# A change to a kernel

A Trainium2 kernel in Tile for eight cores. Each change is traced through the code before it is run; then its result is given, and at the end why.

## The inputs

From the reference program:

~~~python
D_MODEL = 1024
BATCH = 1
SEQ = 256
DEPTH = 2
CTX_LEN = 256
GRID_W = 64
ROPE_BASE = 10000.0
NORM_EPS = 1e-6
LN_EPS = 1e-5
NEG_INF = -1e30
N_MOD = 9
FFN_RES = 0.5
D_FF = 2816
A_HEADS = 8
A_KV_HEADS = 2
A_HEAD_DIM = 64
A_WINDOW = 128
A_BLOCK = 128
B_CH = 512
B_KERNEL = 31
A_Q_W = A_HEADS * A_HEAD_DIM
A_KV_W = A_KV_HEADS * A_HEAD_DIM
AB_IN_W = A_Q_W + 2 * A_KV_W + 2 * B_CH
AB_OUT_W = A_Q_W + B_CH
C_HEADS = 8
C_Q_LORA = 256
C_KV_LORA = 256
C_NOPE = 128
C_ROPE = 64
C_V = 128
C_BLOCK = 128
kernel_name = "hybrid_prefix_dit_macaron_block"
_drawn_inputs = setup_float32
def setup_float32(seed: int = 0) -> dict:
    key = jax.random.key(0)
    ks = jax.random.split(key, 32)
    f32 = jnp.float32
    n_even = (DEPTH + 1) // 2
    n_odd = DEPTH // 2
    def w(k, shape, fan_in, gain=1.0):
        return jax.random.normal(k, shape, f32) * (gain * fan_in ** -0.5)
    def ones_noise(k, shape):
        return 1.0 + 0.02 * jax.random.normal(k, shape, f32)
    def small(k, shape):
        return 0.02 * jax.random.normal(k, shape, f32)
    return {
        "x": jax.random.normal(ks[0], (BATCH, SEQ, D_MODEL), f32),
        "c": jax.random.normal(ks[1], (BATCH, D_MODEL), f32),
        "ctx": jax.random.normal(ks[2], (BATCH, CTX_LEN, D_MODEL), f32),
        "c_ctx": jax.random.normal(ks[3], (D_MODEL,), f32),
        "w_mod": w(ks[4], (DEPTH, D_MODEL, N_MOD * D_MODEL), D_MODEL, 0.5),
        "b_mod": small(ks[5], (DEPTH, N_MOD * D_MODEL)),
        "g_norm": ones_noise(ks[6], (DEPTH, 3, D_MODEL)),
        "ffn_w_in": w(ks[7], (DEPTH, 2, D_MODEL, 2 * D_FF), D_MODEL),
        "ffn_w_out": w(ks[8], (DEPTH, 2, D_FF, D_MODEL), D_FF),
        "ab_w_in": w(ks[9], (n_even, D_MODEL, AB_IN_W), D_MODEL),
        "a_sink": 0.5 * jax.random.normal(ks[10], (n_even, A_HEADS), f32),
        "b_w_dw": w(ks[11], (n_even, B_KERNEL, B_CH), B_KERNEL),
        "b_b_dw": small(ks[12], (n_even, B_CH)),
        "b_ln_g": ones_noise(ks[13], (n_even, B_CH)),
        "b_ln_b": small(ks[14], (n_even, B_CH)),
        "ab_w_out": w(ks[15], (n_even, AB_OUT_W, D_MODEL), AB_OUT_W),
        "c_w_dq": w(ks[16], (n_odd, D_MODEL, C_Q_LORA), D_MODEL),
        "c_g_q": ones_noise(ks[17], (n_odd, C_Q_LORA)),
        "c_w_uq": w(ks[18], (n_odd, C_Q_LORA, C_HEADS * (C_NOPE + C_ROPE)), C_Q_LORA),
        "c_w_dkv": w(ks[19], (n_odd, D_MODEL, C_KV_LORA + C_ROPE), D_MODEL),
        "c_g_kv": ones_noise(ks[20], (n_odd, C_KV_LORA)),
        "c_w_uk": w(ks[21], (n_odd, C_KV_LORA, C_HEADS * C_NOPE), C_KV_LORA),
        "c_w_uv": w(ks[22], (n_odd, C_KV_LORA, C_HEADS * C_V), C_KV_LORA),
        "c_w_o": w(ks[23], (n_odd, C_HEADS * C_V, D_MODEL), C_HEADS * C_V),
        "g_final": ones_noise(ks[24], (D_MODEL,)),
    }
def setup_float32(seed=0):
    import zlib
    import numpy as np
    out = dict(_drawn_inputs(seed))
    spreads = {}
    factors = {'b_mod': 2.697,
     'g_norm': 8.0,
     'a_sink': 8.0,
     'b_b_dw': 28.725,
     'b_ln_g': 37.213,
     'b_ln_b': 41.964,
     'c_g_q': 8.0,
     'c_g_kv': 22.354,
     'g_final': 23.341}
    for name, (base, spread) in spreads.items():
        noise = np.random.default_rng([zlib.crc32(name.encode()), seed]).standard_normal(out[name].shape)
        drawn = base * np.exp(spread * noise) if base else spread * noise
        out[name] = __import__('jax').numpy.asarray(drawn.astype(out[name].dtype))
    for name, factor in factors.items():
        out[name] = (out[name] * factor).astype(out[name].dtype)
    return out
def setup_inputs():
    return {k: jnp.asarray(v).astype(jnp.bfloat16) for k, v in setup_float32(0).items()}
~~~

## The kernel

This version passes the check below. Parts that the changes do not touch are left out, as marked.

~~~python
from contextlib import ExitStack
import ml_dtypes
import numpy as np
import concourse.bass as bass
from concourse import mybir
BF = mybir.dt.bfloat16
F16 = mybir.dt.float16
F32 = mybir.dt.float32
ALU = mybir.AluOpType
ACT = mybir.ActivationFunctionType
AX = mybir.AxisListType
GROUPS = [list(range(8))]
SHARD = ("core_a", "core_b", "hbm")
FF = 352
FFC = [(0, 128), (128, 128), (256, 96)]
ACTS = 0.125
XS = 0.0625
def input_shard_spec():
    return {
        "ffn_w_out": (None, None, SHARD, None),
        "a_sink": (None, SHARD),
        "b_w_dw": (None, None, SHARD),
# ... lines 23 to 30 left out
def rope_np():
    t = np.arange(256)
    inv = 10000.0 ** (-np.arange(0, 32, 2, dtype=np.float32) / 32)
    ar = (t // 64).astype(np.float32)[:, None] * inv
    ac = (t % 64).astype(np.float32)[:, None] * inv
    ang = np.concatenate([ar, ar, ac, ac], axis=-1).astype(np.float32)
    return np.cos(ang).astype(np.float32), np.sin(ang).astype(np.float32)
def rot_np(n):
    m = np.zeros((n, n), np.float32)
    for b in range(0, n, 32):
        for i in range(16):
            m[b + 16 + i, b + i] = -1.0
            m[b + i, b + 16 + i] = 1.0
    return m
class Clock:
    def __init__(self):
        self.free = {e: 0.0 for e in ("T", "V", "A", "P", "D")}
        self.writes, self.reads, self.slots, self.born = {}, {}, {}, {}
        self.duty, self.row = {}, -1
    @staticmethod
    def span(ap):
        (pitch, _), *rest = ap.ap
        off = ap.offset % pitch if isinstance(ap.offset, int) and pitch else 0
        return off, off + sum((n - 1) * abs(st) for st, n in rest) + 1
    def ready(self, ap, eng):
        lo, hi = self.span(ap)
        t = self.born.get(ap.name, 0.0)
        for a, b, f, e in self.writes.get(ap.name, ()):
            if a < hi and lo < b:
                hop = 0 if e == eng == "T" else 125 if e == eng else 200 if e == "T" else 0 if e == "D" else 150
                t = max(t, f + hop)
        return t
# ... lines 63 to 82 left out
    def arrive(self, ap, t):
        lo, hi = self.span(ap)
        self.writes.setdefault(ap.name, []).append((lo, hi, t, "D"))
    def heat(self, busy):
        w = int(self.free["T"] // 3413)
        self.duty[w] = self.duty.get(w, 0.0) + busy
        return 1.0 if self.duty.get(w - 1, 0.0) > 1260 else 1.63
    def bank(self, tag, n, name):
        q = self.slots.setdefault(tag, [])
        if len(q) >= n:
            old = q[-n]
            t = max([f for _, _, f, _ in self.writes.get(old, ())] + list(self.reads.get(old, {}).values()) + [0.0])
            self.born[name] = t + 150
        q.append(name)
class Timed:
    def __init__(self, eng, key, clock, last):
        self.eng, self.key, self.clock, self.last = eng, key, clock, last
    def __getattr__(self, op):
# ... lines 101 to 134 left out
def kernel(tc, ins, outs):
    nc = tc.nc
    st = ExitStack()
    wp = st.enter_context(tc.sbuf_pool(name="wp", bufs=1))
    sb = st.enter_context(tc.sbuf_pool(name="sb", bufs=1))
    ps = st.enter_context(tc.psum_pool(name="ps", bufs=1))
    clk = Clock()
    last = {}
    V, A, P, T = (Timed(e, k, clk, last) for e, k in ((nc.vector, "V"), (nc.scalar, "A"), (nc.gpsimd, "P"), (nc.tensor, "T")))
    def bank(tag, dt=F32):
        n = {"w": 4, "ms": 3, "fill": 1}[tag]
        t = ps.tile([128, 512 if dt == F32 else 1024], dt, name="b_" + tag, tag=tag, bufs=n)
        clk.bank(tag, n, t[:].name)
        return t
    pid = nc.sync.partition_id()
    loaded = [1200.0]
    def dma(out, in_, eng=None, small=False):
        i = (eng or nc.sync).dma_start(out=out, in_=in_)
        if out.name in tiles:
            n = 1
            for d in out.shape:
                n *= d
            run = out.ap[-1][1] * (4 if "32" in str(out.dtype) else 2)
            loaded[0] += max(10 if small else 50, n * (4 if "32" in str(out.dtype) else 2) / (350 if run >= 512 else 180))
            clk.arrive(out, loaded[0] + 1900)
        return i
    class Known:
        def __contains__(self, name):
            return True
    tiles = Known()
# ... lines 165 to 172 left out
    cs_d = nc.inline_tensor(
        np.stack([np.tile(cosn.T, (2, 1)), np.tile(sinn.T, (2, 1))], 1).astype(np.float32), "c_cs")
# ... lines 175 to 178 left out
    def after(inst, earlier, why):
        tc.add_manual_dep(inst, earlier, mybir.DependencyInfo(mybir.DependencyClass.Sync, mybir.DependencyReason.DATA),
                          reason=why)
    def raw(i):
        return getattr(i, "inst", getattr(i, "ins", i))
    def load(out, in_, key):
        pending.append((key, out, in_))
    def issue(gate=None):
        key, out, in_ = pending.pop(0)
        t = loaded[0]
        i = raw(dma(out=out, in_=in_))
        if gate is not None:
            after(i, gate.name, "load pacing")
        if all(k != key for k, _, _ in pending):
            arrived.add(key)
            flags.add(("loaded", key))
        return loaded[0] - t
    def need(key):
        while key not in arrived:
            issue()
    def adma(out, in_):
        return dma(out, in_, nc.scalar, small=True)
    cc16 = wp.tile([16, 128], BF, name="cc16")
# ... lines 202 to 204 left out
    for s in ("h", "x"):
        xin[s] = sb.tile([128, 2, 1024], BF, name="xin_" + s, tag="yb_" + s)
    def load_xin(s, a):
        src = ins["ctx" if s == "h" else "x"][0].rearrange("(a p) d -> p a d", p=128)
        dma(out=xin[s][:, a], in_=src[:, a])
    load_xin("h", 0)
    load_xin("h", 1)
    ident = wp.tile([128, 128], BF, name="ident")
    adma(out=ident[:], in_=ident_d[:])
    wm = ins["w_mod"]
    wm0a = wp.tile([128, 8, 256], BF, name="wm0a")
    dma(out=wm0a[:], in_=wm[0].rearrange("(k p) n -> p k n", p=128)[:, :, bass.ds(pid * 256, 256)])
    bm0 = wp.tile([1, 256], BF, name="bm0")
    dma(out=bm0[:], in_=ins["b_mod"][0:1, bass.ds(pid * 256, 256)])
    sma = wp.tile([48, 128], BF, name="sma")
    adma(out=sma[:], in_=ins["g_norm"][:].rearrange("l n (c p) -> (l n c) p", p=128))
    wi, wo = {}, {}
    def alloc_ffn(l, j):
        wi[l, j] = wp.tile([128, 8, 2, FF], BF, name=f"wi{l}{j}", tag="wi00" if l + j in (0, 2) else f"wi{l}{j}")
        wo[l, j] = wp.tile([128, 3, 1024], BF, name=f"wo{l}{j}", tag="wo00" if l + j in (0, 2) else f"wo{l}{j}")
    def load_ffn_in(l, j):
        src = ins["ffn_w_in"][l, j].rearrange("(k p) (g n) -> p k g n", p=128, g=2)
        for g in range(2):
            for k in range(0, 8, 4):
                load(wi[l, j][:, k:k + 4, g], src[:, k:k + 4, g, bass.ds(pid * FF, FF)], ("wi", l, j))
    def load_ffn_out(l, j):
        src = ins["ffn_w_out"][l, j]
        load(wo[l, j][:, 0:2], src[0:256].rearrange("(k p) n -> p k n", p=128), ("wo", l, j))
        load(wo[l, j][0:96, 2], src[256:352], ("wo", l, j))
    alloc_ffn(0, 0)
    load_ffn_in(0, 0)
    for _ in range(3):
        issue()
    for a in range(2):
        load(xin["x"][:, a], ins["x"][0].rearrange("(a p) d -> p a d", p=128)[:, a], "xin_x")
    load_ffn_out(0, 0)
    wm0b = wp.tile([128, 8, 896], BF, name="wm0b", tag="big")
    srcm = wm[0].rearrange("(k p) n -> p k n", p=128)
    for k in range(0, 8, 2):
        load(wm0b[:, k:k + 2], srcm[:, k:k + 2, bass.ds(pid * 896 + 2048, 896)], "wm0b")
    bm0b = wp.tile([1, 896], BF, name="bm0b")
    load(bm0b[:], ins["b_mod"][0:1, bass.ds(pid * 896 + 2048, 896)], "wm0b")
    xown = {}
    for s, nm in (("h", "ctx"), ("x", "x")):
        xown[s] = wp.tile([32, 1024], BF, name="xown_" + s)
        load(xown[s][:], ins[nm][0, bass.ds(pid * 32, 32), :], "xown")
    smb = wp.tile([128, 128], BF, name="smb")
    P.memset(smb[:], 0.0)
# ... lines 253 to 258 left out
    sink = wp.tile([128, 1], BF, name="sink")
    load(sink[:], ins["a_sink"][:].broadcast_to([128, 1]), "smb")
    bdw = wp.tile([1, 64], BF, name="bdw")
    load(bdw[:], ins["b_b_dw"][:], "smb")
    fold = wp.tile([128, 2, 32], BF, name="fold")
    load(fold[:], fold_d[:], "smb")
    perm = wp.tile([128, 128], BF, name="perm")
    load(perm[:], perm_d[:], "wab")
    wab = wp.tile([128, 8, 320], BF, name="wab")
    srcab = ins["ab_w_in"][0].rearrange("(k p) n -> p k n", p=128)
    kv = pid // 4
    for i, off in enumerate((pid * 64, kv * 64 + 512, pid * 64 + 768, pid * 64 + 1280, kv * 64 + 640)):
        load(wab[:, :, i * 64:(i + 1) * 64], srcab[:, :, bass.ds(off, 64)], "wab")
    cs = wp.tile([128, 2, 256], F32, name="cs")
    load(cs[:], cs_d[:], "wab")
    mask = wp.tile([128, 2, 256], BF, name="mask")
    load(mask[:], mask_d[:].rearrange("(a p) k -> p a k", p=128), "wab")
    wabo = wp.tile([128, 1024], BF, name="wabo")
    load(wabo[0:64], ins["ab_w_out"][0, bass.ds(pid * 64, 64), :], "wabo")
    load(wabo[64:128], ins["ab_w_out"][0, bass.ds(pid * 64 + 512, 64), :], "wabo")
    wm1 = wp.tile([128, 8, 1152], BF, name="wm1")
    srcm1 = wm[1].rearrange("(k p) n -> p k n", p=128)
    for k in range(8):
        load(wm1[:, k], srcm1[:, k, bass.ds(pid * 1152, 1152)], "wm1")
    bm1 = wp.tile([1, 1152], BF, name="bm1")
    load(bm1[:], ins["b_mod"][1:2, bass.ds(pid * 1152, 1152)], "wm1")
    alloc_ffn(0, 1)
    load_ffn_in(0, 1)
    load_ffn_out(0, 1)
    alloc_ffn(1, 0)
    load_ffn_in(1, 0)
    load_ffn_out(1, 0)
    wdd = wp.tile([128, 8, 576], BF, name="wdd", tag="wdd")
# ... lines 292 to 294 left out
    wuq = wp.tile([128, 2, 192], BF, name="wuq")
    load(wuq[:], ins["c_w_uq"][0].rearrange("(k p) n -> p k n", p=128), "wu")
    wuk = wp.tile([128, 2, 128], BF, name="wuk")
    load(wuk[:], ins["c_w_uk"][0].rearrange("(k p) n -> p k n", p=128), "wu")
    wuv = wp.tile([128, 2, 128], BF, name="wuv")
    load(wuv[:], ins["c_w_uv"][0].rearrange("(k p) n -> p k n", p=128), "wu")
    wco = wp.tile([128, 1024], BF, name="wco")
    load(wco[:], ins["c_w_o"][0], "wco")
    st.enter_context(tc.manual_schedule(engines={mybir.EngineType.PE, mybir.EngineType.Activation, mybir.EngineType.DVE}))
    id16 = wp.tile([128, 128], F16, name="id16")
    V.tensor_copy(id16[:], ident[:])
    idf = wp.tile([32, 32], F32, name="idf")
    V.tensor_copy(idf[:], ident[0:32, 0:32])
    onesb = wp.tile([128, 1], BF, name="onesb")
    P.memset(onesb[:], 1.0)
    mhalf = wp.tile([128, 4], F32, name="mhalf")
    P.memset(mhalf[:], -0.5)
    onerow = wp.tile([1, 128], BF, name="onerow")
    P.memset(onerow[:], 1.0)
    brow = wp.tile([1, 4], BF, name="brow")
    P.memset(brow[:], 0.0)
    P.memset(brow[:, 0:2], 1.0)
    def tanh_half(out, in_):
        A.activation(out, in_, ACT.Tanh, scale=0.5)
    cps = bank("ms", BF)
    T.transpose(cps[:, 0:16], cc16[:], ident[0:16, 0:16])
    cth = wp.tile([128, 16], F32, name="cth")
    tanh_half(cth[:], cps[:, 0:16])
    csl = wp.tile([128, 16], F32, name="csl")
    V.scalar_tensor_tensor(csl[:], cth[:], 1.0, cps[:, 0:16], op0=ALU.add, op1=ALU.mult)
    V.tensor_scalar(csl[:], csl[:], 0.5, None, op0=ALU.mult)
    cst = wp.tile([128, 8, 4], F16, name="cst")
    csv = csl[:].rearrange("p (s k) -> p k s", s=2)
    V.tensor_copy(cst[:, :, 0:2], csv)
    V.tensor_tensor(cst[:, :, 2:4], csv, cst[:, :, 0:2], op=ALU.subtract)
    def collective(dst, src, stream, repeat=None, rearrange=None):
        with tc.collective(replica_groups=GROUPS, shared_outs=[dst], sems=1, stream=stream) as cc:
            (recv,) = cc.sems
            view = src
            if rearrange is not None:
                view = src.rearrange_multi_partition("(h l) S f -> h l S f", l=16)
            inc = cc.remote_dma_broadcast_einops(dst, view, remote_sem=recv, repeat=repeat, rearrange=rearrange)
            cc.wait_inc(recv, inc, acquire=[dst])
        n = 1
        for d in src.shape:
            n *= d
        n *= (4 if "32" in str(src.dtype) else 2) * (8 if repeat else 1)
        clk.arrive(dst, max(clk.ready(src, "D"), clk.free["P"]) + 570 + max(100, n / 360) + 570)
    me = {}
    def mod_piece(wt, bt, ncol, name, rest, then=None):
# ... lines 345 to 353 left out
        mhi = sb.tile([128, nb, 2], F32, name="mh_" + name)
        V.tensor_copy(mhi[:], tv[:, :, 0:2])
        mine = sb.tile([128, nb, 2], F32, name="mm_" + name)
        V.tensor_tensor(mine[:], mhi[:], tv[:, :, 2:4], op=ALU.add)
        every = wp.tile([128, 8, 2 * nb], F32, name="me_" + name)
        collective(every[:], mine[:].rearrange("p b s -> p (b s)"), "m", repeat="R p f -> S p R f")
        me[name] = every[:].rearrange("p r (b s) -> p (r b) s", s=2)
        if then is not None:
            then()
        yield C, every[:]
    smt = wp.tile([128, 48], F32, name="smt")
    smtb = wp.tile([128, 128], F32, name="smtb")
    def gcol(l, n):
        return smt[:, (l * 3 + n) * 8:(l * 3 + n) * 8 + 8]
    SI = {"x": 0, "h": 1}
    Am, Bm, B16 = {}, {}, {}
    def set_mods(l, n, shift, scale):
        t = wp.tile([128, 8, 2], F32, name=f"A{l}{n}")
        V.scalar_tensor_tensor(t[:], scale, 1.0, gcol(l, n).unsqueeze(2).broadcast_to([128, 8, 2]),
                               op0=ALU.add, op1=ALU.mult)
        Am[l, n] = t
        Bm[l, n] = shift
        if (l, n) != (0, 0):
            V.tensor_scalar(t[:], t[:], XS, None, op0=ALU.mult)
            B16[l, n] = wp.tile([128, 8, 2], F16, name=f"B{l}{n}")
            V.tensor_copy(B16[l, n][:], shift)
    biasw = {}
    def ffn_shift(l, j, n):
        yield "wait", ("A", l, n)
        yield "wait", ("loaded", ("wi", l, j))
        w = wi[l, j]
        yield C, w[:], B16[l, n][:]
        pb = bank("ms")
        for c, (o, m) in enumerate(FFC):
            for g in range(2):
                i = 4 * c + 2 * g
                for k in range(8):
                    T.matmul(pb[0:m, i:i + 2], lhsT=w[:, k, g, o:o + m], rhs=B16[l, n][:, k], start=(k == 0), stop=(k == 7))
            yield
        t = wp.tile([128, 3, 2, 2], F32, name=f"bw{l}{j}")
        biasw[l, j] = t
        P.memset(t[:], 0.0)
        V.tensor_copy(t[:, 0:2].rearrange("p c g s -> p (c g s)"), pb[:, 0:8])
        V.tensor_copy(t[0:96, 2].rearrange("p g s -> p (g s)"), pb[0:96, 8:12])
        V.tensor_scalar(t[:, :, 1], t[:, :, 1], ACTS, None, op0=ALU.mult)
        flags.add(("shift", l, j))
    bab = wp.tile([128, 2, 2], F32, name="bab")
    bvb = wp.tile([128, 2, 64], F32, name="bvb")
    bhalf = wp.tile([128, 2], F32, name="bhalf")
    bdd = wp.tile([128, 5, 2], F32, name="bdd")
    DD = [(0, 128), (128, 128), (320, 128), (448, 128), (256, 64)]
    def shifts():
# ... lines 406 to 408 left out
        yield C, wab[:], b[:]
        pb = bank("ms")
        for i in range(2):
            for k in range(8):
                T.matmul(pb[:, 2 * i:2 * i + 2], lhsT=wab[:, k, 128 * i:128 * i + 128], rhs=b[:, k], start=(k == 0), stop=(k == 7))
        for i in range(2):
            for k in range(8):
                T.matmul(pb[:, 64 * i + 64:64 * i + 128], lhsT=b[:, k, i:i + 1].broadcast_to([128, 128]), rhs=wab[:, k, 256:320],
                         start=(k == 0), stop=(k == 7))
        V.tensor_copy(bab[:].rearrange("p i s -> p (i s)"), pb[:, 0:4])
        V.tensor_copy(bvb[:].rearrange("p i d -> p (i d)"), pb[:, 64:192])
        V.tensor_scalar(bhalf[:], bab[:, 1], 0.5, None, op0=ALU.mult)
        flags.add(("shift", "ab"))
# ... lines 422 to 427 left out
        yield C, wdd[:], b[:]
        pb = bank("ms")
        for i, (o, m) in enumerate(DD):
            for k in range(8):
                T.matmul(pb[0:m, 2 * i:2 * i + 2], lhsT=wdd[:, k, o:o + m], rhs=b[:, k], start=(k == 0), stop=(k == 7))
        V.tensor_copy(bdd[:, 0:4].rearrange("p i s -> p (i s)"), pb[:, 0:8])
        V.tensor_copy(bdd[0:64, 4], pb[0:64, 8:10])
        flags.add(("shift", "dd"))
        yield
# ... lines 437 to 439 left out
    def set_gate(l, n, ap, mult):
        t = wp.tile([128, 8, 2], F32, name=f"G{l}{n}")
        V.tensor_scalar(t[:], ap, mult, None, op0=ALU.mult)
        gates[l, n] = t
    C = "chain"
# ... lines 445 to 447 left out
    def first_norm(s):
        ss = wp.tile([128, 2], F32, name="ss0_" + s)
        ms = wp.tile([128, 2], F32, name="ms0_" + s)
        rs = wp.tile([128, 2], F32, name="rs0_" + s)
        dg = sb.tile([128, 2, 128], F16, name="dg0", bufs=2)
        for a in range(2):
            junk = sb.tile([128, 1024], BF, name="junk")
            A.activation(junk[:], xin[s][:, a], ACT.Square, accum_out=ss[:, a:a + 1])
        V.tensor_scalar(ms[:], ss[:], 1.0 / 1024, 1e-6, op0=ALU.mult, op1=ALU.add)
        P.tensor_tensor(rs[:], ms[:], mhalf[:, 0:2], op=ALU.pow)
        for a in range(2):
            V.tensor_scalar(dg[:, a], id16[:], rs[:, a:a + 1], None, op0=ALU.mult)
        yield C, dg[:], xin[s][:]
        xm = sb.tile([128, 8, 256], F16, name="xm0_" + s, tag="a2_" + s)
        xm0[s] = xm
        tps = []
        def evac():
            c0, tp = tps.pop(0)
            for c in (c0, c0 + 1):
                sc, bi = Am[0, 0][:, c, SI[s]:SI[s] + 1], Bm[0, 0][:, c, SI[s]:SI[s] + 1]
                src = tp[:, (c - c0) * 256:(c - c0) * 256 + 256]
                if c0 % 4:
                    A.activation(xm[:, c], src, ACT.Identity, scale=sc, bias=bi)
                else:
                    V.tensor_scalar(xm[:, c], src, sc, bi, op0=ALU.mult, op1=ALU.add)
        if s == "x":
            yield "wait", ("A", 0, 0)
        for c0 in range(0, 8, 2):
            if len(tps) == 3 or (s == "x" and len(tps) == 1):
                yield "wait", ("A", 0, 0)
                evac()
# ... lines 479 to 489 left out
    def residual(s):
        tp = bank("ms", BF)
        for c in range(8):
            T.transpose(tp[:, c * 32:c * 32 + 32], xown[s][:, c * 128:c * 128 + 128], ident[0:32, 0:32])
        xhi[s] = wp.tile([128, 256], BF, name="xhi_" + s)
        xlo[s] = wp.tile([128, 256], F16, name="xlo_" + s)
        V.tensor_copy(xhi[s][:], tp[:, 0:256])
    def evac_y(pb, d, half, ybuf, gate, eng):
        src = pb[:, half * 256:half * 256 + 256].rearrange("p (S t) -> p S t", t=32)
        if eng:
            A.activation(ybuf[:, :, d], src, ACT.Copy, scale=1.0 if gate is None else gate[:, d])
        elif gate is None:
            V.tensor_copy(ybuf[:, :, d], src)
        else:
            V.tensor_scalar(ybuf[:, :, d], src, gate[:, d], None, op0=ALU.mult)
    def ffn(s, l, j, rhs, rsb, gate):
        yield "load", ("wi", l, j)
        yield "load", ("wo", l, j)
        w, w2 = wi[l, j], wo[l, j]
        act = sb.tile([128, 3, 256], F16, name="act_" + s)
        if rsb is not None:
            yield "wait", ("shift", l, j)
        i = SI[s]
        for c, (o, m) in enumerate(FFC):
            pb = bank("w")
            sg = sb.tile([128, 256], F32, name="sg", bufs=2)
            for g in range(2):
                for k in range(8):
                    T.matmul(pb[0:m, g * 256:g * 256 + 256], lhsT=w[:, k, g, o:o + m], rhs=rhs(k),
                             start=(k == 0), stop=(k == 7))
                    if k == 3:
                        yield
                if g == 0:
                    if rsb is None:
                        A.activation(sg[0:m], pb[0:m, 0:256], ACT.Silu)
                    else:
                        gr = sb.tile([128, 256], F32, name="gr", bufs=2)
                        V.tensor_tensor(gr[0:m], pb[0:m, 0:256], rsb[0:m], op=ALU.mult)
                        A.activation(sg[0:m], gr[0:m], ACT.Silu, bias=biasw[l, j][0:m, c, 0, i:i + 1])
                    yield
            if rsb is None:
                V.scalar_tensor_tensor(act[0:m, c], pb[0:m, 256:512], ACTS, sg[0:m], op0=ALU.mult, op1=ALU.mult)
            else:
                ur = sb.tile([128, 256], F32, name="ur", bufs=2)
                V.scalar_tensor_tensor(ur[0:m], pb[0:m, 256:512], ACTS, rsb[0:m], op0=ALU.mult, op1=ALU.mult)
                V.scalar_tensor_tensor(act[0:m, c], ur[0:m], biasw[l, j][0:m, c, 1, i:i + 1], sg[0:m], op0=ALU.add, op1=ALU.mult)
            yield
        ybuf = sb.tile([128, 8, 8, 32], F16, name="yb_" + s, tag="yb_" + s)
        def mm(pb, d, c, first, last):
            m = FFC[c][1]
            T.matmul(pb[:, (d % 2) * 256:(d % 2) * 256 + 256], lhsT=w2[0:m, c, d * 128:d * 128 + 128],
                     rhs=act[0:m, c], start=first, stop=last)
        pbs = [bank("w"), bank("w")]
        for i in range(2):
            for e in range(2):
                for c in range(2):
                    mm(pbs[i], 2 * i + e, c, c + e == 0, False)
        yield C, act[:, 2]
        for i in range(2):
            for e in range(2):
# ... lines 550 to 552 left out
        yield
        for ds, eng in (((4, 5), 1), ((6,), 0), ((7,), 1)):
            pb = bank("w")
            for d in ds:
                for c in range(3):
                    mm(pb, d, c, c == 0, c == 2)
            for d in ds:
                evac_y(pb, d, d % 2, ybuf, gate, eng)
            yield
        return ybuf
    def reduce_add(s, ybuf, gate=None):
        a2 = sb.tile([128, 8, 256], F16, name="a2_" + s, tag="a2_" + s)
        collective(a2[:], ybuf[:].rearrange("p S d t -> p S (d t)"), "a" + s, rearrange="R h l S f -> S (R l) h f")
        yield C, a2[:]
        rd = bank("ms")
        if gate is None:
            for j in range(4):
                o = slice(32 * j, 32 * j + 32)
# ... lines 571 to 576 left out
        for b in range(2):
            for j in range(4):
                T.matmul(rd[32 * j:32 * j + 32, 0:256], lhsT=fold[:, b], rhs=a2[:, 2 * j + b],
                         start=(gate is not None and b == 0), stop=(b == 1))
        if gate is None:
            return rd[:, 0:256].rearrange("p (c t) -> p c t", t=32)
        xg = sb.tile([128, 8, 32], F32, name="xgt")
        V.tensor_tensor(xg[:], rd[:, 0:256].rearrange("p (c t) -> p c t", t=32),
                        gate_of(*gate[1:], s).broadcast_to([128, 8, 32]), op=ALU.mult)
        V.tensor_tensor(xg[:], xg[:], xhi[s][:].rearrange("p (c t) -> p c t", t=32), op=ALU.add)
        return xg[:]
    def mean_square(sq, s, sc=1.0):
        sp = bank("ms")
        for c in range(8):
            T.matmul(sp[0:32, 0:1], lhsT=sq[:, c], rhs=onesb[:], start=(c == 0), stop=(c == 7))
        ms = sb.tile([32, 1], F32, name="ms_" + s)
        V.tensor_scalar(ms[:], sp[0:32, 0:1], 1.0 / (1024 * sc * sc), 1e-6 / (sc * sc), op0=ALU.mult, op1=ALU.add)
        rs = sb.tile([32, 1], F32, name="rs_" + s)
        P.tensor_tensor(rs[:], ms[:], mhalf[0:32, 0:1], op=ALU.pow)
        return rs
    def scaled(s, xr, l, n):
        yield "wait", ("A", l, n)
        xo = sb.tile([128, 8, 32], F16, name="xo_" + s)
        V.tensor_tensor(xo[:], xr, Am[l, n][:, :, SI[s]:SI[s] + 1].broadcast_to([128, 8, 32]), op=ALU.mult)
        return xo
    def inverse_rms(s, xr):
        sq = sb.tile([128, 8, 32], BF, name="sq_" + s)
        A.activation(sq[:], xr, ACT.Square)
        yield C, sq[:]
        rs = mean_square(sq, s, 1.0 / XS)
        hi = xhi[s][:].rearrange("p (c t) -> p c t", t=32)
        A.copy(hi, xr)
        V.tensor_tensor(xlo[s][:].rearrange("p (c t) -> p c t", t=32), xr, hi, op=ALU.subtract)
        yield C, rs[:]
        rb = bank("ms")
        T.matmul(rb[:, 0:32], lhsT=rs[:].broadcast_to([32, 128]), rhs=idf[:], start=True, stop=True)
        rr = sb.tile([128, 32], F32, name="rr_" + s)
        V.tensor_copy(rr[:], rb[:, 0:32])
        return rr
    def norm_gather(s, xr, l, n):
        xo = yield from scaled(s, xr, l, n)
        g = sb.tile([128, 8, 256], F16, name="xg_" + s, tag="xg_" + s)
        collective(g[:], xo[:].rearrange("p c t -> p (c t)"), "g" + s, repeat="R p f -> S p R f")
        rr = yield from inverse_rms(s, xr)
        rsb = sb.tile([128, 8, 32], F32, name="rsb_" + s)
        collective(rsb[:], rr[:], "c" + s, repeat="R p f -> S p R f")
        yield C, g[:]
        stage[s] += 1
        gv = g[:].rearrange("p r (c t) -> p r c t", t=32)
        return (lambda k: gv[:, :, k, :]), rsb[:].rearrange("p r t -> p (r t)")
    def gate_of(l, n, s):
        return gates[l, n][:, :, SI[s]:SI[s] + 1]
    wtap = wp.tile([128, 16], F32, name="wtap")
    dtap = wp.tile([128, 16, 64], BF, name="dtap")
    id2 = wp.tile([128, 64], BF, name="id2")
    lngb = wp.tile([64, 2], F32, name="lngb")
    sinkf = wp.tile([128, 2], F32, name="sinkf")
    def conv_consts():
        P.memset(wtap[:], 0.0)
        V.tensor_scalar(wtap[0:64, :], smtb[0:64, 64:96:2], 0.5, None, op0=ALU.mult)
        V.tensor_scalar(wtap[64:128, 0:15], smtb[64:128, 65:95:2], 0.5, None, op0=ALU.mult)
        V.tensor_copy(id2[0:64], ident[0:64, 0:64])
        V.tensor_copy(id2[64:128], ident[64:128, 64:128])
        P.tensor_tensor(dtap[:], id2[:].unsqueeze(1).broadcast_to([128, 16, 64]),
                        wtap[:].unsqueeze(2).broadcast_to([128, 16, 64]), op=ALU.mult)
        V.tensor_scalar(lngb[:], smtb[0:64, 95:97], 0.5, None, op0=ALU.mult)
        V.tensor_copy(sinkf[:, 0:1], sink[:])
        V.tensor_scalar(sinkf[:, 1:2], sinkf[:, 0:1], -1.0, None, op0=ALU.mult)
    kT = wp.tile([64, 512], F16, name="kT")
    vA = wp.tile([128, 4, 64], F16, name="vA")
    qTs = {}
    onef = wp.tile([1, 1], F32, name="onef")
    P.memset(onef[:], 1.0)
    def ab_in(s, rhs, rsb):
        k0 = 0 if s == "x" else 256
        i = SI[s]
        yield "wait", ("shift", "ab")
        pq = bank("w")
        for k in range(8):
            T.matmul(pq[:, 0:256], lhsT=wab[:, k, 0:128], rhs=rhs(k), start=(k == 0), stop=(k == 7))
            if k == 3:
                yield
        qT = wp.tile([64, 256], F16, name="qT_" + s)
        qTs[s] = qT
        qs = sb.tile([128, 256], F32, name="rt0")
        V.tensor_tensor(qs[:], pq[:, 0:256], rsb, op=ALU.mult)
        if s == "x":
            qk = sb.tile([128, 256], F16, name="qk16")
            A.activation(qk[:], qs[:], ACT.Identity, bias=bab[:, 0, i:i + 1])
            t1 = sb.tile([128, 256], F32, name="rt1")
            V.scalar_tensor_tensor(t1[:], qs[:], bab[:, 0, i:i + 1], cs[:, 0], op0=ALU.add, op1=ALU.mult)
        else:
            A.activation(qT[:], qs[0:64], ACT.Identity, bias=bab[0:64, 0, i:i + 1])
            A.activation(kT[:, k0:k0 + 256], qs[64:128], ACT.Identity, bias=bab[64:128, 0, i:i + 1])
        yield
        pv = bank("ms")
        for a in range(2):
            for k in range(8):
                for j in range(4):
                    T.matmul(pv[32 * j:32 * j + 32, a * 64:a * 64 + 64], lhsT=rhs(k)[:, 4 * a + j, :],
                             rhs=wab[:, k, 256:320], start=(k == 0), stop=(k == 7))
        for a in range(2):
            T.matmul(pv[:, 128 + a:129 + a], lhsT=rsb[0:1, a * 128:a * 128 + 128], rhs=onef[:], start=True, stop=True)
        rcol = sb.tile([128, 2], F32, name="rcol_" + s)
        V.tensor_copy(rcol[:], pv[:, 128:130])
        for a in range(2):
            V.scalar_tensor_tensor(vA[:, k0 // 128 + a], pv[:, a * 64:a * 64 + 64], rcol[:, a:a + 1], bvb[:, i],
                                   op0=ALU.mult, op1=ALU.add)
        if s == "x":
            yield C, qk[:]
            pr = bank("ms")
            T.matmul(pr[:, 0:256], lhsT=perm[:], rhs=qk[:], start=True, stop=True)
            t2 = sb.tile([128, 256], F32, name="rt2")
            V.tensor_tensor(t2[:], pr[:, 0:256], cs[:, 1], op=ALU.mult)
            V.tensor_tensor(qT[:], t1[0:64], t2[0:64], op=ALU.add)
            V.tensor_tensor(kT[:, k0:k0 + 256], t1[64:128], t2[64:128], op=ALU.add)
        flags.add(("kv", s))
        yield C, qT[:], kT[:, k0:k0 + 256]
    def conv(s, rhs, rsb, cat):
# ... lines 696 to 702 left out
        ag = sb.tile([128, 256], F32, name="cvg")
        V.tensor_tensor(ag[:], pa[:, 0:256], rsb, op=ALU.mult)
        sgm = sb.tile([64, 256], F32, name="sgm")
        A.activation(sgm[:], ag[64:128], ACT.Tanh, scale=0.5, bias=bhalf[64:128, i:i + 1])
        V.tensor_scalar(ag[0:64], ag[0:64], bab[0:64, 1, i:i + 1], None, op0=ALU.add)
        y2 = wp.tile([128, 286], F16, name="y2_" + s)
# ... lines 709 to 718 left out
        yc = sb.tile([128, 2, 64], F32, name="yc_" + s)
        stt = sb.tile([128, 4], F32, name="stt_" + s)
        A.copy(yc[:], pc[:, 0:128].rearrange("p (a d) -> p a d", a=2))
        V.reduce_sum(stt[:, 0:2], yc[:], axis=AX.X)
        for a in range(2):
            junk = sb.tile([128, 64], F32, name="junk2")
            A.activation(junk[:], yc[:, a], ACT.Square, accum_out=stt[:, 2 + a:3 + a])
        sta = sb.tile([128, 8, 4], F32, name="sta_" + s)
        collective(sta[:], stt[:], "c" + s, repeat="R p f -> S p R f")
        yield C, sta[:]
        sm4 = sb.tile([128, 4], F32, name="sm4_" + s)
        V.reduce_sum(sm4[:], sta[:].rearrange("p r f -> p f r"), axis=AX.X)
        mu = sb.tile([128, 4], F32, name="mu_" + s)
        V.tensor_scalar(mu[:], sm4[:], 1.0 / 512, None, op0=ALU.mult)
        m2 = sb.tile([128, 2], F32, name="m2_" + s)
# ... lines 734 to 736 left out
        rs = sb.tile([128, 2], F32, name="rsc_" + s)
        P.tensor_tensor(rs[:], m2[:], mhalf[:, 0:2], op=ALU.pow)
        yield "sleep", rs[:]
        z = sb.tile([128, 2, 64], F16, name="z_" + s)
        for a in range(2):
            V.tensor_scalar(z[:, a], yc[:, a], mu[:, a:a + 1], rs[:, a:a + 1], op0=ALU.subtract, op1=ALU.mult)
        yield C, z[:]
        pz = [bank("ms"), bank("ms")]
# ... lines 745 to 747 left out
        zz = sb.tile([64, 256], F32, name="zz")
        th = sb.tile([64, 256], F32, name="zth")
        A.activation(th[:], pz[0][0:64, 0:256], ACT.Tanh, scale=lngb[:, 0:1], bias=lngb[:, 1:2])
        V.tensor_scalar(zz[:], pz[1][0:64, 0:256], lngb[:, 0:1], lngb[:, 1:2], op0=ALU.mult, op1=ALU.add)
        V.scalar_tensor_tensor(cat[64:128, :], th[:], 1.0, zz[:], op0=ALU.add, op1=ALU.mult)
        flags.add(("conv", s))
    def attention(s, scores, nk, scale, vtile, vc, vd, cat, sinkcol):
        soft = []
        for blocks in ([(0, 1)] if nk == 256 else [(0,), (1,)]):
            n = len(blocks)
            S = bank("w")
            for i, a in enumerate(blocks):
                scores(a, S[:, i * nk:i * nk + nk])
            rm = sb.tile([128, 2], F32, name="rm", bufs=2)
            V.reduce_max(rm[:, 0:n], S[:, 0:n * nk].rearrange("p (a k) -> p a k", k=nk), axis=AX.X)
            nm = sb.tile([128, 2], F32, name="nm", bufs=2)
            if sinkcol is not None:
                V.tensor_scalar(nm[:, 0:n], rm[:, 0:n], -scale, sinkcol[:, 1:2], op0=ALU.mult, op1=ALU.min)
            else:
                V.tensor_scalar(nm[:, 0:n], rm[:, 0:n], -scale, None, op0=ALU.mult)
            Pm = sb.tile([128, 512], F16, name="Pm", bufs=2)
            den = sb.tile([128, 2], F32, name="den", bufs=2)
            es = None
            if sinkcol is not None:
                es = sb.tile([128, 2], F32, name="es", bufs=2)
                A.activation(es[:, 0:n], nm[:, 0:n], ACT.Exp, bias=sinkcol[:, 0:1])
            for i in range(n):
                A.activation(Pm[:, i * nk:i * nk + nk], S[:, i * nk:i * nk + nk], ACT.Exp, scale=scale,
                             bias=nm[:, i:i + 1], accum_out=den[:, i:i + 1])
            soft.append((blocks, Pm, den, es))
            yield
        pts = {}
        for blocks, Pm, den, es in soft:
            n = len(blocks)
            if es is not None:
                V.tensor_tensor(den[:, 0:n], den[:, 0:n], es[:, 0:n], op=ALU.add)
            ri = sb.tile([128, 2], F32, name="ri", bufs=2)
            V.reciprocal(ri[:, 0:n], den[:, 0:n])
            for i, a in enumerate(blocks):
                dg = sb.tile([128, 128], F16, name="dga", bufs=2)
                V.tensor_scalar(dg[:], id16[:], ri[:, i:i + 1], None, op0=ALU.mult)
                yield C, dg[:], Pm[:, i * nk:i * nk + nk]
                pts[a] = sb.tile([128, 512], F16, name="pts", bufs=2)
                for c0 in range(0, nk, 256):
                    pt = bank("w")
                    for c in range(0, 256, 128):
                        o = i * nk + c0 + c
                        T.matmul(pt[:, c:c + 128], lhsT=Pm[:, o:o + 128], rhs=dg[:], start=True, stop=True)
                    if c0:
                        V.tensor_copy(pts[a][:, c0:c0 + 256], pt[:, 0:256])
                    else:
                        A.copy(pts[a][:, c0:c0 + 256], pt[:, 0:256])
                yield
        op = bank("ms")
        for a in range(2):
            yield C, pts[a][:, 0:nk]
            for i, c in enumerate(vc):
                T.matmul(op[0:vd, a * 128:a * 128 + 128], lhsT=vtile[:, c], rhs=pts[a][:, i * 128:i * 128 + 128],
                         start=(i == 0), stop=(i == len(vc) - 1))
        A.copy(cat[0:vd, :], op[0:vd, 0:256])
    def proj_out(s, cat, w, gate):
        ybuf = sb.tile([128, 8, 8, 32], F16, name="yb_" + s, tag="yb_" + s)
        yield C, cat[:]
        for ds, eng in (((0, 1), 1), ((2, 3), 0), ((4, 5), 1), ((6,), 0), ((7,), 0)):
            pb = bank("w")
            for d in ds:
                o = (d % 2) * 256
                T.matmul(pb[:, o:o + 256], lhsT=w[:, d * 128:d * 128 + 128], rhs=cat[:], start=True, stop=True)
            for d in ds:
                evac_y(pb, d, d % 2, ybuf, gate, eng)
            yield
        return ybuf
    knT = wp.tile([128, 512], F16, name="knT")
    krT = wp.tile([64, 512], F16, name="krT")
    vC = wp.tile([128, 4, 128], F16, name="vC")
    qn = wp.tile([128, 256], F16, name="qn")
    qr = wp.tile([64, 256], F16, name="qr")
    def latent(s, xr):
# ... lines 826 to 829 left out
        cols = DD[0:2] + (DD[2:4] if s == "x" else []) + DD[4:5]
        nb = len(cols)
        n = nb - 1
        rr_of = inverse_rms(s, xr)
        yield next(rr_of)
        pl = bank("w")
        for i, (o, m) in enumerate(cols):
            for k in range(8):
                T.matmul(pl[0:m, 32 * i:32 * i + 32], lhsT=wdd[:, k, o:o + m], rhs=xo[:, k], start=(k == 0), stop=(k == 7))
            if i == 0:
                step = next(rr_of)
        yield step
        rr = yield from rr_of
        lt = sb.tile([128, 5, 32], F32, name="lt_" + s)
        i = SI[s]
        V.tensor_tensor(lt[:, 0:n], pl[:, 0:32 * n].rearrange("p (a t) -> p a t", t=32),
                        rr[:].unsqueeze(1).broadcast_to([128, n, 32]), op=ALU.mult)
        V.tensor_tensor(lt[:, 0:n], lt[:, 0:n], bdd[:, 0:n, i:i + 1].broadcast_to([128, n, 32]), op=ALU.add)
        sq = sb.tile([128, 4, 32], BF, name="lsq_" + s)
        A.activation(sq[:, 0:n], lt[:, 0:n], ACT.Square)
        pay = sb.tile([128, 5, 32], F16, name="pay_" + s)
        P.memset(pay[:], 0.0)
        pg = sb.tile([128, 4, 32], F32, name="pg_" + s)
        V.tensor_tensor(pg[:, 0:n], lt[:, 0:n], smtb[:, 8:8 + n].unsqueeze(2).broadcast_to([128, n, 32]), op=ALU.mult)
        V.tensor_tensor(lt[0:64, 4], pl[0:64, 32 * n:32 * n + 32], rr[0:64], op=ALU.mult)
        A.activation(pay[0:64, n], lt[0:64, 4], ACT.Identity, bias=bdd[0:64, 4, i:i + 1])
        yield C, sq[:, 0:n]
        nl = n // 2
        sp = bank("ms")
        for i in range(n):
            T.matmul(sp[0:32, i // 2:i // 2 + 1], lhsT=sq[:, i], rhs=onesb[:], start=(i % 2 == 0), stop=(i % 2 == 1))
        ms = sb.tile([32, 2], F32, name="lms_" + s)
        V.tensor_scalar(ms[:, 0:nl], sp[0:32, 0:nl], 1.0 / 256, 1e-6, op0=ALU.mult, op1=ALU.add)
        rs = sb.tile([32, 2], F32, name="lrs_" + s)
        P.tensor_tensor(rs[:, 0:nl], ms[:, 0:nl], mhalf[0:32, 0:nl], op=ALU.pow)
        yield C, rs[:, 0:nl]
        rb = bank("ms")
        for i in range(nl):
            T.matmul(rb[:, 32 * i:32 * i + 32], lhsT=rs[:, i:i + 1].broadcast_to([32, 128]), rhs=idf[:], start=True, stop=True)
        V.tensor_tensor(pay[:, 0:n].rearrange("p (i a) t -> p i a t", a=2), pg[:, 0:n].rearrange("p (i a) t -> p i a t", a=2),
                        rb[:, 0:32 * nl].rearrange("p (i t) -> p i t", t=32).unsqueeze(2).broadcast_to([128, nl, 2, 32]),
                        op=ALU.mult)
        g = wp.tile([128, 8, nb * 32], F16, name="lg_" + s)
# ... lines 873 to 875 left out
    def mla_kv(s, g):
        yield "load", "wu"
        k0 = 0 if s == "x" else 256
        if s == "x":
# ... lines 880 to 882 left out
            q16 = sb.tile([128, 256], F16, name="q16")
            V.tensor_copy(q16[64:128, :].rearrange("p (r t) -> p r t", t=32), g[0:64, :, 4])
            A.copy(q16[0:64], pn[0:64, 256:512])
            t1 = sb.tile([128, 256], F32, name="rt1")
# ... lines 887 to 891 left out
        if s == "x":
# ... lines 893 to 899 left out
            t2 = sb.tile([128, 256], F32, name="rt2")
# ... lines 901 to 914 left out
    def final(xr):
        sq = sb.tile([128, 8, 32], BF, name="sq_x")
        A.activation(sq[:], xr, ACT.Square)
        xa = sb.tile([128, 8, 32], BF, name="xaf")
        V.tensor_tensor(xa[:], xr, smtb[:, 0:8].unsqueeze(2).broadcast_to([128, 8, 32]), op=ALU.mult)
        yield C, sq[:]
        rs = mean_square(sq, "x")
        yield C, xa[:]
        fo = sb.tile([32, 2, 512], BF, name="fo")
        fa = [wp.tile([32, 8, 512], BF, name=f"fa{i}", tag=("big", "wdd")[i]) for i in range(2)]
# ... lines 925 to 935 left out
    def start_loads():
        loaded[0] = max(loaded[0], last["gate"][1] + 1300)
        while "wo" not in [k[0] for k in arrived]:
            issue(last["gate"][0])
    def mods():
# ... lines 941 to 969 left out
        set_gate(0, 2, m0[:, 48:56], 0.5 / ACTS)
        yield "wait", ("loaded", "wm1")
        yield C, wm1[:, 7], bm1[:]
        yield from mod_piece(wm1, bm1, 1152, "1", 1000)
# ... lines 974 to 981 left out
    def stream(s):
# ... lines 983 to 995 left out
        rhs, rsb = yield from norm_gather(s, xr, 0, 1)
        yield "load", "wab"
        yield "load", "smb"
        cat = sb.tile([128, 256], F16, name="cat_" + s)
# ... lines 1000 to 1006 left out
        def scores(a, S):
            qs = qTs[s][:, a * 128:a * 128 + 128]
            if s == "x":
                T.matmul(S, lhsT=qs, rhs=kT[:], start=True, stop=False)
                T.matmul(S[:, 0:256], lhsT=ident[:], rhs=mask[:, a], start=False, stop=True)
            else:
                T.matmul(S, lhsT=qs, rhs=kT[:, 256:512], start=True, stop=True)
# ... lines 1014 to 1019 left out
        rhs, rsb = yield from norm_gather(s, xr, 0, 2)
# ... lines 1021 to 1023 left out
        rhs, rsb = yield from norm_gather(s, xr, 1, 0)
# ... lines 1025 to 1031 left out
        cat = sb.tile([128, 256], F16, name="cat_x")
        def scores2(a, S):
            T.matmul(S, lhsT=qn[:, a * 128:a * 128 + 128], rhs=knT[:], start=True, stop=False)
            T.matmul(S, lhsT=qr[:, a * 128:a * 128 + 128], rhs=krT[:], start=False, stop=True)
# ... lines 1036 to 1039 left out
        rhs, rsb = yield from norm_gather(s, xr, 1, 2)
# ... lines 1041 to 1047 left out
    warm = wp.tile([128, 256], F16, name="warm")
    P.memset(warm[:], 1.0)
    next_load = 0.0
    while procs:
# ... lines 1052 to 1073 left out
        elif step[0] == "load":
            need(step[1])
        elif step[0] == "wait":
            if step[1] not in flags:
                blocked[n] = step[1]
# ... lines 1079 to 1082 left out
~~~

## The check

Each version is built for the chip and then run in the instruction-level simulator with its race detector on. The run must end, and the outputs must be finite and agree with the reference within bounds. A version can fail by a data race, a semaphore race, a deadlock, NaN or inf, wrong values, a read of memory that it has not written, or a refusal by the build. The simulator fills memory that was never written with NaN and refuses most reads of bytes that still belong to an earlier tile. Tile gives a tile its slot at its first write; tiles of one tag take their slots in the order in which the code first writes them, while other ready work may be reordered; a deadlock over slots is found when the kernel is built.

## Change 1, to the kernel above

~~~diff
--- before.py
+++ after.py
@@ -222,17 +222,18 @@
     def alloc_ffn(l, j):
         wi[l, j] = wp.tile([128, 8, 2, FF], BF, name=f"wi{l}{j}", tag="wi00" if l + j in (0, 2) else f"wi{l}{j}")
         wo[l, j] = wp.tile([128, 3, 1024], BF, name=f"wo{l}{j}", tag="wo00" if l + j in (0, 2) else f"wo{l}{j}")
-    def load_ffn_in(l, j):
+    def load_ffn_in(l, j, step=2):
         src = ins["ffn_w_in"][l, j].rearrange("(k p) (g n) -> p k g n", p=128, g=2)
         for g in range(2):
-            for k in range(0, 8, 4):
-                load(wi[l, j][:, k:k + 4, g], src[:, k:k + 4, g, bass.ds(pid * FF, FF)], ("wi", l, j))
+            for k in range(0, 8, step):
+                load(wi[l, j][:, k:k + step, g], src[:, k:k + step, g, bass.ds(pid * FF, FF)], ("wi", l, j))
     def load_ffn_out(l, j):
         src = ins["ffn_w_out"][l, j]
-        load(wo[l, j][:, 0:2], src[0:256].rearrange("(k p) n -> p k n", p=128), ("wo", l, j))
+        for k in range(2):
+            load(wo[l, j][:, k], src[128 * k:128 * k + 128], ("wo", l, j))
         load(wo[l, j][0:96, 2], src[256:352], ("wo", l, j))
     alloc_ffn(0, 0)
-    load_ffn_in(0, 0)
+    load_ffn_in(0, 0, 4)
     for _ in range(3):
         issue()
     for a in range(2):
@@ -279,7 +280,8 @@
     wm1 = wp.tile([128, 8, 1152], BF, name="wm1")
     srcm1 = wm[1].rearrange("(k p) n -> p k n", p=128)
     for k in range(8):
-        load(wm1[:, k], srcm1[:, k, bass.ds(pid * 1152, 1152)], "wm1")
+        for c in range(0, 1152, 576):
+            load(wm1[:, k, c:c + 576], srcm1[:, k, bass.ds(pid * 1152 + c, 576)], "wm1")
     bm1 = wp.tile([1, 1152], BF, name="bm1")
     load(bm1[:], ins["b_mod"][1:2, bass.ds(pid * 1152, 1152)], "wm1")
     alloc_ffn(0, 1)
@@ -314,6 +316,10 @@
     brow = wp.tile([1, 4], BF, name="brow")
     P.memset(brow[:], 0.0)
     P.memset(brow[:, 0:2], 1.0)
+    onef = wp.tile([1, 1], F32, name="onef")
+    P.memset(onef[:], 1.0)
+    dmy = wp.tile([1, 1], F32, name="dmy")
+    A.activation(dmy[:], onef[:], ACT.Silu)
     def tanh_half(out, in_):
         A.activation(out, in_, ACT.Tanh, scale=0.5)
     cps = bank("ms", BF)
@@ -389,7 +395,6 @@
                 i = 4 * c + 2 * g
                 for k in range(8):
                     T.matmul(pb[0:m, i:i + 2], lhsT=w[:, k, g, o:o + m], rhs=B16[l, n][:, k], start=(k == 0), stop=(k == 7))
-            yield
         t = wp.tile([128, 3, 2, 2], F32, name=f"bw{l}{j}")
         biasw[l, j] = t
         P.memset(t[:], 0.0)
@@ -510,30 +515,41 @@
         if rsb is not None:
             yield "wait", ("shift", l, j)
         i = SI[s]
-        for c, (o, m) in enumerate(FFC):
-            pb = bank("w")
-            sg = sb.tile([128, 256], F32, name="sg", bufs=2)
+        bw = biasw.get((l, j))
+        for cs_ in ((0, 1), (2,)):
+            n = len(cs_)
+            m = FFC[cs_[0]][1]
+            sg = sb.tile([128, 2, 256], F32, name="sg", bufs=2)
             for g in range(2):
-                for k in range(8):
-                    T.matmul(pb[0:m, g * 256:g * 256 + 256], lhsT=w[:, k, g, o:o + m], rhs=rhs(k),
-                             start=(k == 0), stop=(k == 7))
-                    if k == 3:
-                        yield
-                if g == 0:
-                    if rsb is None:
-                        A.activation(sg[0:m], pb[0:m, 0:256], ACT.Silu)
+                pb = bank("w")
+                for c in cs_:
+                    o = FFC[c][0]
+                    for k in range(8):
+                        T.matmul(pb[0:m, (c % 2) * 256:(c % 2) * 256 + 256], lhsT=w[:, k, g, o:o + m], rhs=rhs(k),
+                                 start=(k == 0), stop=(k == 7))
+                        if k == 3 or (k == 7 and c == 0):
+                            yield
+                src = pb[0:m, 0:256 * n].rearrange("p (c t) -> p c t", t=256)
+                if rsb is None:
+                    if g == 0:
+                        A.activation(sg[0:m, 0:n], src, ACT.Silu)
                     else:
-                        gr = sb.tile([128, 256], F32, name="gr", bufs=2)
-                        V.tensor_tensor(gr[0:m], pb[0:m, 0:256], rsb[0:m], op=ALU.mult)
-                        A.activation(sg[0:m], gr[0:m], ACT.Silu, bias=biasw[l, j][0:m, c, 0, i:i + 1])
-                    yield
-            if rsb is None:
-                V.scalar_tensor_tensor(act[0:m, c], pb[0:m, 256:512], ACTS, sg[0:m], op0=ALU.mult, op1=ALU.mult)
-            else:
-                ur = sb.tile([128, 256], F32, name="ur", bufs=2)
-                V.scalar_tensor_tensor(ur[0:m], pb[0:m, 256:512], ACTS, rsb[0:m], op0=ALU.mult, op1=ALU.mult)
-                V.scalar_tensor_tensor(act[0:m, c], ur[0:m], biasw[l, j][0:m, c, 1, i:i + 1], sg[0:m], op0=ALU.add, op1=ALU.mult)
-            yield
+                        V.scalar_tensor_tensor(act[0:m, cs_[0]:cs_[0] + n], src, ACTS, sg[0:m, 0:n], op0=ALU.mult, op1=ALU.mult)
+                else:
+                    rsn = rsb[0:m].unsqueeze(1).broadcast_to([m, n, 256])
+                    gr = sb.tile([128, 2, 256], F32, name="gr")
+                    if g == 0:
+                        V.tensor_tensor(gr[0:m, 0:n], src, rsn, op=ALU.mult)
+                        for c in cs_:
+                            A.activation(sg[0:m, c % 2], gr[0:m, c % 2], ACT.Silu, bias=bw[0:m, c, 0, i:i + 1])
+                    else:
+                        V.scalar_tensor_tensor(gr[0:m, 0:n], src, ACTS, rsn, op0=ALU.mult, op1=ALU.mult)
+                        for c in cs_:
+                            V.scalar_tensor_tensor(act[0:m, c], gr[0:m, c % 2], bw[0:m, c, 1, i:i + 1], sg[0:m, c % 2],
+                                                   op0=ALU.add, op1=ALU.mult)
+                if g == 0 and n == 1:
+                    table(("silu", l), ACT.Exp if j == 0 else None, 2)
+                yield
         ybuf = sb.tile([128, 8, 8, 32], F16, name="yb_" + s, tag="yb_" + s)
         def mm(pb, d, c, first, last):
             m = FFC[c][1]
@@ -602,11 +618,11 @@
     def inverse_rms(s, xr):
         sq = sb.tile([128, 8, 32], BF, name="sq_" + s)
         A.activation(sq[:], xr, ACT.Square)
-        yield C, sq[:]
-        rs = mean_square(sq, s, 1.0 / XS)
         hi = xhi[s][:].rearrange("p (c t) -> p c t", t=32)
         A.copy(hi, xr)
         V.tensor_tensor(xlo[s][:].rearrange("p (c t) -> p c t", t=32), xr, hi, op=ALU.subtract)
+        yield C, sq[:]
+        rs = mean_square(sq, s, 1.0 / XS)
         yield C, rs[:]
         rb = bank("ms")
         T.matmul(rb[:, 0:32], lhsT=rs[:].broadcast_to([32, 128]), rhs=idf[:], start=True, stop=True)
@@ -626,6 +642,11 @@
         return (lambda k: gv[:, :, k, :]), rsb[:].rearrange("p r t -> p (r t)")
     def gate_of(l, n, s):
         return gates[l, n][:, :, SI[s]:SI[s] + 1]
+    uses = {}
+    def table(key, func, count):
+        uses[key] = uses.get(key, 0) + 1
+        if func is not None and uses[key] == count:
+            A.activation(dmy[0:1, 0:1], onef[:], func)
     wtap = wp.tile([128, 16], F32, name="wtap")
     dtap = wp.tile([128, 16, 64], BF, name="dtap")
     id2 = wp.tile([128, 64], BF, name="id2")
@@ -645,8 +666,6 @@
     kT = wp.tile([64, 512], F16, name="kT")
     vA = wp.tile([128, 4, 64], F16, name="vA")
     qTs = {}
-    onef = wp.tile([1, 1], F32, name="onef")
-    P.memset(onef[:], 1.0)
     def ab_in(s, rhs, rsb):
         k0 = 0 if s == "x" else 256
         i = SI[s]
@@ -774,6 +793,8 @@
             for i in range(n):
                 A.activation(Pm[:, i * nk:i * nk + nk], S[:, i * nk:i * nk + nk], ACT.Exp, scale=scale,
                              bias=nm[:, i:i + 1], accum_out=den[:, i:i + 1])
+            if blocks[-1] == 1:
+                table(("exp", vd), ACT.Silu, 2 if vd == 64 else 1)
             soft.append((blocks, Pm, den, es))
             yield
         pts = {}
@@ -798,9 +819,9 @@
                     else:
                         A.copy(pts[a][:, c0:c0 + 256], pt[:, 0:256])
                 yield
+        yield C, pts[0][:, 0:nk], pts[1][:, 0:nk]
         op = bank("ms")
         for a in range(2):
-            yield C, pts[a][:, 0:nk]
             for i, c in enumerate(vc):
                 T.matmul(op[0:vd, a * 128:a * 128 + 128], lhsT=vtile[:, c], rhs=pts[a][:, i * 128:i * 128 + 128],
                          start=(i == 0), stop=(i == len(vc) - 1))
~~~

### Trace

1. Hunks in order:
- `load_ffn_in` gets `step=2`, and (0,0) passes 4. `load_ffn_out` splits k in 0..1. Tiles `wi`, `wo`.
- `wm1` loads are cut into 576-column halves.
- `onef` moves up, `dmy` [1,1] F32 is new, and a Silu runs on it.
- `ffn_shift` loses its inner `yield`; its "ms" bank is touched.
- `ffn` pairs chunks 0 and 1. `pb` (tag "w") is now per g, `sg` and `gr` become [128,2,256], `ur` is gone, and `table` is called.
- `inverse_rms`: the `hi`/`xlo` writes move before the first yield.
- `table` and `uses` are new.
- The old `onef` lines are removed.
- `attention`: a `table` call is added, and two yields merge into one before `op = bank("ms")`.

2. Loads. With step 2, k = 0, 2, 4, 6 give `wi[:, 0:2]`, `[:, 2:4]`, `[:, 4:6]` and `[:, 6:8]` for both g: 8 pieces, all 16 (k, g) blocks. For (0,0), step 4 gives 4 pieces. Three go out by `for _ in range(3)`, and the fourth stays pending as before. `wo[:, k]` is [128,1024] against rows 0:128 and 128:256, then rows 256:352 go to `wo[0:96, 2]`. Does a key count as arrived before its last piece? `if all(k != key for k, _, _ in pending)` scans the remaining pieces, so three pieces of `("wo",0,0)` must all go before the flag. Both `start_loads` and `need` loop until arrival.

3. `wm1`: for c = 0 and 576 the destination is `wm1[:, k, c:c+576]` and the source starts at `pid * 1152 + c`. Core 7 ends at 8064+576+576 = 9216, the full width of `N_MOD * D_MODEL`. The two halves tile 1152 exactly. `bm1` remains the last piece under key "wm1", so the wait `("loaded", "wm1")` still covers all 17 DMAs.

4. Could (1,1), sharing slot "wi00", overwrite (0,0) while it is being read? The tag `"wi00" if l + j in (0, 2)` is unchanged, and the slot changes hands only after the release of the earlier tile, whichever piece writes first. Pacing is in hidden main-loop lines, so its exact moment cannot be formed. The wait sits on the sync queue's DMA. `ffn` for (0,0) needs only weights queued ahead of (1,1), so the printed lines show no cycle.

5. `onef` and `dmy`: `P.memset(onef[:], 1.0)` precedes `A.activation(dmy[:], onef[:], ACT.Silu)`, across engines, and the tracked dependency orders them. `ab_in` later reads the same object through the closure. `dmy` is written only on ScalarE, never read, and Silu or Exp of 1.0 is finite. Writing [1,1] F32 in SBUF is legal there. `table` is defined after `ffn` in the text but called only when the generators run, after all definitions.

6. `table` counts. For key ("silu",0), the h and x passes with j=0 give 1 and 2, so Exp is touched at 2. Later j=1 calls pass `None`. For ("exp",64), the second attention reaches 2. These are dummy activations; a wrong count would cost table loads and no values, because only `dmy` is written. The Trainium skill on ScalarE tables says a function missing from the active set writes wrong results, and that a load is placed before every activation needing one; that placement does not rest on the dummies.

7. `ffn_shift`: only a scheduling point is gone. The function still has earlier yields, so it stays a generator. Columns 0..11 of `pb` are written in six two-column groups, each finished by k=7 before the next starts. Rows 96:128 of columns 8:12 are not read.

8. `ffn`, group (0,1), g=0: m=128. c=0 writes columns 0:256 with k 0..7, and c=1 writes 256:512. Does c=1's `start` spoil c=0's sum? The Trainium skill's PSUM page says `first_mm` clears bits, not data, over the bank; c=0 had stopped at k=7, and nothing adds to it again. Yields at k==3 leave a group open, but its bank belongs to a live tile and no other tile shares it.

9. The reads: `src` is [128,2,256] over exactly the columns written. Group (2,): n=1, m=96, columns (2%2)*256 = 0:256, and `src` is [96,1,256]. `act[0:m, cs_[0]:cs_[0]+n]` becomes 0:2, then 2:3. Later `mm` reads chunk 2 with m=96, matching. Each VectorE instruction has at most one PSUM tensor (`src`); `rsn` and `sg` are in SBUF, all starting at partition 0.

10. Arithmetic with `rsb`: gate = Silu(psum*rsb + bw[...,0]); up = (psum*ACTS*rsb + bw[...,1]) * sg, where index 1 was already scaled by ACTS. This equals the old formula for each chunk. `bw = biasw.get((l, j))` comes after `yield "wait", ("shift", l, j)`, and the flag is added after `biasw[l, j] = t`, so it is not None where used. `[128,256]` unsqueezed at 1 broadcasts to [m,n,256] properly.

11. Slots. `gr` has one buffer, and two streams use it. Can a holder keep it across a yield? Each `gr` is written and fully consumed before the `yield` closing that g; the g=1 tile waits for the g=0 Silu reads already queued. `sg` survives from g=0 to g=1, one per stream, two streams, `bufs=2`: a stream's next `sg` comes only after its last was read. "w": one `pb` per stream here, at most two through `pbs`, so at most four against four slots.

12. Space: `sg` goes from 2×1024 to 2×2048 bytes. `gr` plus `ur` were 4×1024, and `gr` is now 2048. The net is zero, plus `dmy`.

13. `inverse_rms`: `hi` is overwritten earlier. Who still needs the old `xhi`? `xr` was completed in `reduce_add`, whose add from `xhi` is emitted before, and tracked dependencies hold the write behind it. `xlo` follows `A.copy(hi, xr)` and reads both. With `xr` in PSUM the subtract has one PSUM input. `latent` drives this generator by hand: the first `next` returns the `sq` step, the second the `rs` step, `yield from` the rest. The number of yields is still two, so the pairing survives. The earlier last read of `xr` also frees its "ms" bank sooner.

14. `attention`: is `pts[1]` present at the merged yield? For nk=256, blocks (0,1) fill `pts[0]` and `pts[1]`; for nk=512 the two entries of `soft` do. Columns 0:nk are written by the `c0` loop. `pts` has two slots shared by streams. If the other stream writes a third, it waits for matmuls over `pts[0]`. On PE the a=0 matmuls come before a=1 and read only `pts[0]`, so by their data they do not depend on a later `pts` write. `op` is now held over no yield, which lowers "ms" demand.

15. Weighing: no fault follows from any step. The residual risk is the clock-driven interleaving of streams, in hidden lines, whose new order could meet slot waits differently. The riskiest new access is the paired read of `pb` columns 0:512, closed by `(c % 2) * 256` together with the completed c=0 group. The forecast is that the run ends with matching values.

Verdict before the run: it passes the check (chance of passing: 80 in 100).

### Result

The version passed the check.

## Why change 1 passed

A near version deadlocked:

~~~text
concourse.bass_interp.DeadlockException: Deadlock detected!
Tile b_ms_1484 (needed by I-1486, InstMatmult from kernel.py::103) is waiting for a slot of tag 'ms' of pool 'ps' (bufs=3); all of that tag's slots are held by b_ms_1137, b_ms_1396, b_ms_1449.
Tile xg_h_1922 (needed by I-1923, InstRemoteDMABroadcastHostgenTriggerAnt from kernel.py::337) is waiting for a slot of tag 'xg_h' (without tag= or offset=, a tile's tag is its name) of pool 'sb' (bufs=1); all of that tag's slots are held by xg_h_1468.
If the tiles on a line above must be live at the same time, raise bufs= for their tag or give some of them another tag.
[cut]
~~~

From that version to this one:

~~~diff
--- before.py
+++ after.py
@@ -396,5 +396,4 @@
                 for k in range(8):
                     T.matmul(pb[0:m, i:i + 2], lhsT=w[:, k, g, o:o + m], rhs=B16[l, n][:, k], start=(k == 0), stop=(k == 7))
-            yield
         t = wp.tile([128, 3, 2, 2], F32, name=f"bw{l}{j}")
         biasw[l, j] = t
@@ -620,9 +619,9 @@
         sq = sb.tile([128, 8, 32], BF, name="sq_" + s)
         A.activation(sq[:], xr, ACT.Square)
-        yield C, sq[:]
-        rs = mean_square(sq, s, 1.0 / XS)
         hi = xhi[s][:].rearrange("p (c t) -> p c t", t=32)
         A.copy(hi, xr)
         V.tensor_tensor(xlo[s][:].rearrange("p (c t) -> p c t", t=32), xr, hi, op=ALU.subtract)
+        yield C, sq[:]
+        rs = mean_square(sq, s, 1.0 / XS)
         yield C, rs[:]
         rb = bank("ms")
@@ -821,7 +820,7 @@
                         A.copy(pts[a][:, c0:c0 + 256], pt[:, 0:256])
                 yield
+        yield C, pts[0][:, 0:nk], pts[1][:, 0:nk]
         op = bank("ms")
         for a in range(2):
-            yield C, pts[a][:, 0:nk]
             for i, c in enumerate(vc):
                 T.matmul(op[0:vd, a * 128:a * 128 + 128], lhsT=vtile[:, c], rhs=pts[a][:, i * 128:i * 128 + 128],
~~~

The place most likely to break is the "ms" tag, with three PSUM banks for two interleaved streams and the side processes. PE, Activation and DVE are under `tc.manual_schedule`. The near version's message names the rule: `b_ms_1484`, needed by a matmul, waits while `b_ms_1137`, `b_ms_1396` and `b_ms_1449` hold every slot. A holder whose last reader depends on that matmul, or comes in an engine's fixed order behind work that does, cannot let go. `xg_h_1922` waiting for `xg_h_1468` is likely the same blockage seen from another queue.

Each of the three differing places kept such a bank over a yield. `ffn_shift` held `pb` at every chunk's `yield`. Without a gate, `reduce_add` returns a view of `rd`, and `inverse_rms` kept it through `yield C, sq[:]` and then took `sp` in `mean_square`. `attention` held `op` over the second `yield C, pts[a][:, 0:nk]`. A stream is at one place at a time, so it holds `rd` or `op`, not both. Two streams with `rd`, or one with `rd` and the other with `op`, plus one `pb` make three, and `sp` is the fourth. The calls of `reduce_add` are in left-out lines, so this tally is a possible one. The kernel before change 1 had the same yields and passed, so they do not deadlock in every interleaving.

Now `A.copy(hi, xr)` and the `xlo` subtraction come before the yield, `op` is taken after the merged yield and drained before any other, and `pb` is filled and drained without a yield. Which line owned which named tile is not printed; no run isolates one hunk.

On a chip. No chip run of this version is shown, and a pass in the simulator leaves that open.

The trace in hindsight. Step 13 ("frees its "ms" bank sooner") and step 14 ("`op` is now held over no yield") came nearest, but the "ms" banks were never tallied against three.

Step 7 is too narrow where it says "only a scheduling point is gone": the bank's lifetime changed too. The removed `yield` ran three times, once per `FFC` chunk, with the "ms" bank `pb` held each time.

Step 15 named the columns of `pb` in `ffn` as the riskiest access; the bank count was the greater risk. Step 13 also covers the ungated `reduce_add`, whose deciding lines are left out, and step 11 counts "w" without the left-out parts of `conv` and `mla_kv`.

The pass settles step 14's doubt about a third `pts` tile, step 4's about slot "wi00", and step 15's about interleaving, for this build.

To carry over. When a change moves or removes yields in interleaved generators under a manual schedule, list each PSUM tile live across every yield, including views returned to a caller, and add the streams' totals against the tag's `bufs` before the next bank is taken.
